# A change to a kernel

A Trainium2 kernel in Tile. Each change is traced through the code before it is run; then its result is given, and at the end why.

## The inputs

From the reference program:

~~~python
D_MODEL = 1024
BATCH = 1
SEQ = 128
DEPTH = 2
DEC_BATCH = 1
DEC_SEQ = 512
PAST_LEN = 256
GRID_W = 64
EPS = 1e-6
N_EVEN = (DEPTH + 1) // 2
N_ODD = DEPTH // 2
SSD_HEADS = 16
SSD_HEAD_DIM = 64
D_SSD = SSD_HEADS * SSD_HEAD_DIM
SSD_GROUPS = 2
SSD_STATE = 64
SSD_CONV_W = 4
SSD_CHUNK = 128
SSD_CONV_CH = D_SSD + 2 * SSD_GROUPS * SSD_STATE
ATT_HEADS = 8
ATT_HALF_DIM = 64
ATT_V_DIM = 2 * ATT_HALF_DIM
D_ATT = ATT_HEADS * ATT_V_DIM
Q_BLOCK = 128
ROPE_THETA = 10000.0
AXIS_ROT_DIM = ATT_HALF_DIM // 2
D_RNN = 1024
RNN_BLOCKS = 16
RNN_BLOCK_W = D_RNN // RNN_BLOCKS
RNN_CONV_W = 4
RG_C = 8.0
D_FF = 2816
FFN_CONV_W = 3
D_IN_EVEN = D_SSD + SSD_CONV_CH + 2 * SSD_HEADS + 3 * D_ATT
D_IN_ODD = 2 * D_RNN
kernel_name = 'hybrid_ssd_diffattn_rglru_dit_step'
~~~

The reference program's inputs, by name, type and shape:

~~~text
x_prompt: float32 [1, 128, 1024]
x_sample: float32 [1, 512, 1024]
c: float32 [1, 1024]
cache_attn_k: float32 [1, 1, 256, 8, 2, 64]
cache_attn_v: float32 [1, 1, 256, 8, 128]
state_ssd_fwd: float32 [1, 1, 16, 64, 64]
state_ssd_bwd: float32 [1, 1, 16, 64, 64]
state_lru_fwd: float32 [1, 1, 1024]
state_lru_bwd: float32 [1, 1, 1024]
c_ctx: float32 [1024]
w_mod: float32 [2, 1024, 6144]
b_mod: float32 [2, 6144]
norm_mix_g: float32 [2, 1024]
norm_ffn_g: float32 [2, 1024]
ssd_attn_w_in: float32 [1, 1024, 5408]
ssd_conv_w: float32 [1, 4, 1280]
ssd_conv_b: float32 [1, 1280]
ssd_a_log: float32 [1, 2, 16]
ssd_dt_bias: float32 [1, 2, 16]
ssd_d: float32 [1, 16]
ssd_norm_g: float32 [1, 1024]
diff_lambda: float32 [1, 4, 64]
diff_norm_g: float32 [1, 128]
ssd_attn_w_out: float32 [1, 2048, 1024]
lru_w_in: float32 [1, 1024, 2048]
lru_conv_w: float32 [1, 4, 1024]
lru_conv_b: float32 [1, 1024]
lru_wa: float32 [1, 2, 16, 64, 64]
lru_ba: float32 [1, 2, 1024]
lru_wx: float32 [1, 2, 16, 64, 64]
lru_bx: float32 [1, 2, 1024]
lru_lambda: float32 [1, 2, 1024]
lru_w_out: float32 [1, 1024, 1024]
ffn_w_up: float32 [2, 1024, 5632]
ffn_conv_w: float32 [2, 3, 5632]
ffn_conv_b: float32 [2, 5632]
ffn_w_down: float32 [2, 2816, 1024]
final_norm_g: float32 [1024]
~~~

## The kernel

This version passes the check below. Parts that the changes do not touch are left out, as marked.

~~~python
import math
from contextlib import ExitStack
import concourse.bass as bass
import concourse.tile as tile
from concourse import mybir
from concourse._compat import with_exitstack
F32 = mybir.dt.float32
F32R = mybir.dt.float32r
AF = mybir.ActivationFunctionType
OP = mybir.AluOpType
AX = mybir.AxisListType.X
D = 1024
KD = D // 128
NP = 128
NS = 512
GAP = 2
S0 = NP + GAP
NT = S0 + NS
HALF = 322
OFF = 512 - HALF
EPS = 1e-6
D_FF = 2816
NF = D_FF // 128
HEADS = 8
PAST = 256
SWAP16 = list(range(16, 32)) + list(range(16))
CHUNKS = [(0, NP)] + [(S0 + 128 * i, S0 + 128 * (i + 1)) for i in range(NS // 128)]
STREAMS = ((0, slice(0, NP)), (1, slice(S0, NT)))
HALVES = ((0, HALF), (HALF, NT))
FF_CHUNKS = (5, 5, 4, 4, 4)
class Core:
    pass
class Weights:
    def __init__(self, nc, pool, items):
        self.nc, self.pool, self.items = nc, pool, items
        self.loaded = self.parted = self.next = 0
        self.raw, self.parts = {}, {}
        self.n_raw, self.n_part = 3, 3
    def pump(self):
        while self.loaded < len(self.items) and self.loaded < self.parted + self.n_raw:
            ap, kt, w = self.items[self.loaded]
            t = self.pool.tile([128, 8, 128], F32, name="wraw", tag="wraw", bufs=self.n_raw)[:, :kt, :w]
            self.nc.sync.dma_start(t, ap.rearrange("(k p) c -> p k c", p=128))
            self.raw[self.loaded] = t
            self.loaded += 1
    def ahead(self):
        self.pump()
        while self.parted < len(self.items) and self.parted < self.next + self.n_part:
            ap, kt, w = self.items[self.parted]
            raw = self.raw.pop(self.parted)
            hi = self.pool.tile([128, 8, 128], F32R, name="whi", tag="whi", bufs=self.n_part)[:, :kt, :w]
            lo = self.pool.tile([128, 8, 128], F32R, name="wlo", tag="wlo", bufs=self.n_part)[:, :kt, :w]
            self.nc.scalar.copy(hi, raw)
            self.nc.gpsimd.tensor_sub(lo, raw, hi.bitcast(F32))
            self.parts[self.parted] = (hi, lo)
            self.parted += 1
            self.pump()
    def get(self):
        if self.next >= self.parted:
            self.ahead()
        p = self.parts.pop(self.next)
        self.next += 1
        return p
class Mods:
    def __init__(self, nc, pool, todo):
        self.nc, self.pool, self.todo = nc, pool, todo
        self.loaded = self.next = 0
        self.raw = {}
        self.bufs = 2
        self.late = None
    def pump(self, pool=None, n=None):
        bufs = n or self.bufs
        while self.loaded < len(self.todo) and self.loaded < self.next + bufs:
            t = (pool or self.pool).tile([128, 1024], F32, name="mraw", tag="mraw", bufs=bufs)
            self.nc.sync.dma_start(t, self.todo[self.loaded][0])
            self.raw[self.loaded] = t
            self.loaded += 1
    def flush(self):
        if self.late:
            f, self.late = self.late, None
            f()
    def step(self):
        self.flush()
        if self.next < len(self.todo):
            self.todo[self.next][1](self.raw.pop(self.next))
            self.next += 1
            self.pump()
@with_exitstack
def tile_hybrid_step(ctx: ExitStack, tc: tile.TileContext, a, o):
    nc = tc.nc
    k = Core()
    k.nc = nc
    ctx.enter_context(tc.manual_schedule())
    PSUM = bass.MemoryType.PSUM
    const = ctx.enter_context(tc.tile_pool(name="const", bufs=1))
    keep = ctx.enter_context(tc.tile_pool(name="keep", bufs=1))
    wpool = ctx.enter_context(tc.tile_pool(name="weights", bufs=1))
    dpool = ctx.enter_context(tc.tile_pool(name="scratch", bufs=1, space=bass.MemoryType.DRAM))
    ident = const.tile([128, 128], F32, name="ident")
    tri = const.tile([128, 2, 128], F32, name="tri")
    ones = const.tile([128, 128], F32, name="ones")
    zeros = const.tile([128, 32], F32, name="zeros")
    expo = const.tile([128, 8], F32, name="expo")
    X = keep.tile([128, KD, NT], F32, name="X")
    hhi = [keep.tile([128, NT], F32R, name=f"hhi{i}") for i in range(KD)]
    hlo = [keep.tile([128, NT], F32R, name=f"hlo{i}") for i in range(KD)]
    k.sq = keep.tile([128, NT], F32, name="sq")
    PAR = []
    def rows(name, ap, n):
        PAR.append((name, ap, n))
    def vec(ap):
        return ap.rearrange("(r c) -> r c", c=128)
# ... lines 113 to 138 left out
    PC = const.tile([128, nblk * 128], F32, name="PC")
    pcol = {}
    def par(name, i=0, n=1):
        return PC[:, pcol[name] + i:pcol[name] + i + n]
    nc.sync.dma_start(ident, a["k_const"][:, 0:128])
# ... lines 144 to 147 left out
    for t in hhi + hlo:
        nc.scalar.copy(t[:, NP:S0], zeros[:, :GAP])
    modc = [const.tile([128, 2, 48], F32, name=f"modc{l}") for l in range(2)]
    acol = [[const.tile([128, 2, KD], F32, name=f"acol{l}{w}") for w in range(2)] for l in range(2)]
    scp = const.tile([128, KD, 32], F32, name="scp")
    acc_pool = ctx.enter_context(tc.tile_pool(name="acc", bufs=1))
    def fma(out, in0, scalar, in1, op0=OP.mult, op1=OP.add, **kw):
        nc.vector.scalar_tensor_tensor(out, in0, scalar, in1, op0=op0, op1=op1, **kw)
    def make_mod(l, part, kt):
        def run(raw):
            m = small()
            for j in range(4):
                nc.tensor.matmul(m[32 * j:32 * j + 32, :256], scp[:, kt, :], raw[:, j * 256:(j + 1) * 256],
                                 start=True, stop=True)
            if kt == 0:
                k.macc = acc_pool.tile([128, 256], F32, name="macc", tag="macc", bufs=2)
                nc.vector.tensor_copy(k.macc, m[:, :256])
                return
            nc.vector.tensor_add(k.macc, k.macc, m[:, :256])
            if kt == KD - 1:
                M.late = lambda acc=k.macc: finish(acc)
        def finish(acc):
            t2 = small()
            for t in range(2):
                nc.tensor.transpose(t2[:, 128 * t:128 * t + 128], acc[:, 128 * t:128 * t + 128], ident)
            tv = t2[:, :256].rearrange("p (t j r) -> p j t r", t=2, j=4)
            bv = par(f"b_mod{l}", 8 * part, 8).rearrange("p (j t) -> p j t", t=2)
            for s in range(2):
                nc.vector.tensor_add(modc[l][:, s, 8 * part:8 * part + 8].rearrange("p (j t) -> p j t", t=2),
                                     tv[:, :, :, 1 - s], bv)
            if part in (1, 4):
                g = par(("g_mix" if part == 1 else "g_ffn") + str(l), 0, KD)
                for s in range(2):
                    fma(acol[l][part // 4][:, s], modc[l][:, s, 8 * part:8 * part + 8], 1.0, g,
                        op0=OP.add, op1=OP.mult)
        return run
    items = []
    def add_w(ap, r0, kt, c0, w=128):
        items.append((ap[r0:r0 + 128 * kt, c0:c0 + w], kt, w))
    todo = [(a["w_mod"][l, kt * 128:(kt + 1) * 128, part * 1024:(part + 1) * 1024], make_mod(l, part, kt))
            for l in range(2) for part in range(6) for kt in range(KD)]
    mctx = ExitStack()
    M = Mods(nc, mctx.enter_context(tc.tile_pool(name="maps", bufs=1, side="right")), todo)
    w_in = a["ssd_attn_w_in"][0]
    w_out = a["ssd_attn_w_out"][0]
    add_w(w_in, 0, 8, 2048)
    add_w(w_in, 0, 8, 2176)
    add_w(w_in, 0, 8, 2304, 32)
    plan = [("x", 0), ("x", 4), ("x", 1), ("x", 5), ("z", 0), ("z", 4), ("x", 2), ("x", 6), ("z", 1), ("z", 5),
            ("x", 3), ("x", 7), ("z", 2), ("z", 6), ("z", 3), ("z", 7)]
    for what, t in plan:
        add_w(w_in, 0, 8, (1024 if what == "x" else 0) + 128 * t)
    for h in range(HEADS):
        for b in (2336, 3360, 4384):
            add_w(w_in, 0, 8, b + 128 * h)
    for half in range(2):
        for n in range(8):
            add_w(w_out, 1024 * half, 8, 128 * n)
    def early(c):
        return FF_CHUNKS[c] - 1 if 0 < c < len(FF_CHUNKS) - 1 else FF_CHUNKS[c]
    def ffn_items(l):
        up, dn = a["ffn_w_up"][l], a["ffn_w_down"][l]
        base = 0
        starts = []
        for n in FF_CHUNKS:
            starts.append(base)
            base += n
        def ups(c, j0, j1):
            for j in range(starts[c] + j0, starts[c] + j1):
                add_w(up, 0, 8, 128 * j)
                add_w(up, 0, 8, D_FF + 128 * j)
        def downs(c):
            for n in range(8):
                add_w(dn, 128 * starts[c], FF_CHUNKS[c], 128 * n)
        for c, n in enumerate(FF_CHUNKS):
            ups(c, 0, early(c))
            if c:
                downs(c - 1)
            ups(c, early(c), n)
        downs(len(FF_CHUNKS) - 1)
        return starts
    ffn_starts = ffn_items(0)
    lw_in, lw_out = a["lru_w_in"][0], a["lru_w_out"][0]
    for t in range(-2, 8):
        if t >= 0:
            add_w(lw_in, 0, 8, 128 * t)
        if t < 6:
            add_w(lw_in, 0, 8, 1024 + 128 * (t + 2))
    for n in range(8):
        add_w(lw_out, 0, 8, 128 * n)
    ffn_items(1)
    W = Weights(nc, wpool, items)
    k.bg = []
    def tick(n=1):
        for e in list(k.bg):
            e[1] -= n
            while e[1] <= 0:
                try:
                    e[1] += next(e[0])
                except StopIteration:
                    k.bg.remove(e)
                    break
    def spawn(gen):
        e = [gen, 0]
        k.bg.append(e)
        return e
    def until(cond):
        while not cond():
            assert k.bg
            tick(1)
    def drain(*es):
        until(lambda: not any(e in k.bg for e in es))
    def mm3(ps, w, x, c0, c1, p0, start, stop):
        (whi, wlo), (xhi, xlo) = w, x
        nc.tensor.matmul(ps[:whi.shape[-1], p0:p0 + c1 - c0], whi, xhi[:, c0:c1], start=start, stop=False)
        nc.tensor.matmul(ps[:whi.shape[-1], p0:p0 + c1 - c0], whi, xlo[:, c0:c1], start=False, stop=False)
        nc.tensor.matmul(ps[:whi.shape[-1], p0:p0 + c1 - c0], wlo, xhi[:, c0:c1], start=False, stop=stop)
    def wk(w, kt):
        return w[0][:, kt], w[1][:, kt]
    def wide():
        return k.psum.tile([128, 1024], F32, name="wide", tag=k.wide_tag, bufs=k.wide_bufs)
    def gemm(xs, n=1):
        W.ahead()
        ws, ps = [], []
        for _ in range(n):
            ws.append(W.get())
            ps.append(wide())
        for kt, x in enumerate(xs):
            for w, p in zip(ws, ps):
                for c0, c1 in HALVES:
                    mm3(p, wk(w, kt), x, c0, c1, OFF + c0, kt == 0, kt == len(xs) - 1)
                tick(2)
        M.step()
        W.ahead()
        return [p[:, OFF:OFF + NT] for p in ps]
    H = list(zip(hhi, hlo))
    def split_into(pair, src, n0=0, n1=NT, lo_eng=None):
        hi, lo = pair
        nc.scalar.copy(hi[:, n0:n1], src)
        (lo_eng or nc.vector).tensor_sub(lo[:, n0:n1], src, hi[:, n0:n1].bitcast(F32))
    def conv(pool, ps, cw, cb, ntaps, t, nt, tag, bufs):
        out = pool.tile([128, NT], F32, name=tag, tag=tag, bufs=bufs)
        conv_into(out, ps, cw, cb, ntaps, t, nt)
        return out
    def conv_into(out, ps, cw, cb, ntaps, t, nt):
        left = ntaps // 2
        nc.scalar.activation(out, ps, AF.Identity, scale=par(cw, left * nt + t), bias=par(cb, t))
        for j in range(ntaps):
            s = j - left
            if s < 0:
                fma(out[:, -s:], ps[:, :NT + s], par(cw, j * nt + t), out[:, -s:])
            elif s > 0:
                fma(out[:, :NT - s], ps[:, s:], par(cw, j * nt + t), out[:, :NT - s])
    def square_acc(src, first):
        if first:
            nc.scalar.activation(k.sq, src, AF.Square)
        else:
            t = k.tmp.tile([128, NT], F32, name="sqt", tag=k.sq_tag, bufs=k.n_sqt)
            nc.scalar.activation(t, src, AF.Square)
            nc.vector.tensor_add(k.sq, k.sq, t)
    def mtile(tag=None):
        if tag is None:
            tag = k.m_tags.pop(0)
            k.m_tags.append(tag)
        return k.psum.tile([128, 512], F32, name="mt", tag=tag, bufs=1)
    def small():
        return mtile("m" if k.wide_tag == "s" else None)
    def rstd_cols():
        m = mtile()
        for c, (c0, c1) in enumerate(CHUNKS):
            nc.tensor.matmul(m[:, 16 * c:16 * c + 16], k.sq[:, c0:c1], ones[:, :16], start=True, stop=True)
        v = acc_pool.tile([128, 5], F32, name="msq", tag="msq", bufs=2)
        nc.vector.tensor_scalar(v, m[:, 0:80:16], 1.0 / D, EPS, op0=OP.mult, op1=OP.add)
        r = acc_pool.tile([128, 5], F32, name="rstd", tag="rstd", bufs=2)
        nc.gpsimd.tensor_tensor(r, v, expo[:, :5], op=OP.pow)
        return r
    def rstd_rows():
        r = rstd_cols()
        if k.wide_tag == "s":
            w = wide()
            rs, rp = w[:, 512:], w[:, :512]
        else:
            rs, rp = mtile(), mtile()
        for c in range(5):
            out = rp[:, :128] if c == 0 else rs[:, 128 * (c - 1):128 * c]
            nc.tensor.matmul(out, r[:, c:c + 1].to_broadcast([128, 128]), ident, start=True, stop=True)
        return rp[:, :128], rs
    def normed(src, A, B):
        rr = rstd_rows()
        ts = {}
        def low(kt):
            t = ts.pop(kt)
            if kt % 2 or not B:
                (nc.gpsimd if kt % 2 else nc.vector).tensor_sub(hlo[kt], t, hhi[kt].bitcast(F32))
                return
            for s, cols in STREAMS:
                fma(hlo[kt][:, cols], t[:, cols], B(s, kt), hhi[kt][:, cols].bitcast(F32), op0=OP.add, op1=OP.subtract)
        for kt in range(KD):
            t = ts[kt] = k.tmp.tile([128, NT], F32, name="sqt", tag=k.sq_tag, bufs=k.n_sqt)
# ... lines 347 to 359 left out
    def modulated(l, which):
        normed(X, lambda s, kt: acol[l][which][:, s, kt:kt + 1],
               lambda s, kt: modc[l][:, s, 24 * which + kt:24 * which + kt + 1])
    def add_gated(ps, n, l, part):
        for s, cols in STREAMS:
            fma(X[:, n, cols], ps[:, cols], modc[l][:, s, 8 * part + n:8 * part + n + 1], X[:, n, cols])
    k.n_sqt, k.sq_tag = 3, "sqt"
    def psum_plan(pool, narrow):
        k.psum = pool
        k.m_tags = ["m", "o"]
        k.wide_tag, k.wide_bufs = ("s", 2) if narrow else ("g", 3)
    sctx = ExitStack()
    def small_loads():
        pool = sctx.enter_context(tc.tile_pool(name="state", bufs=1, side="right"))
        dtb = pool.tile([128, 32], F32, name="dtb")
        nega = pool.tile([128, 32], F32, name="nega")
        dcol = pool.tile([128, 8], F32, name="dcol")
        def bcast(ap, n):
            return bass.AP(tensor=ap.tensor, offset=ap.offset, ap=[[0, 128], [1, n]])
# ... lines 379 to 385 left out
        for d, nm in enumerate(("state_ssd_fwd", "state_ssd_bwd")):
            t = pool.tile([128, 4, 2, 64], F32, name=f"ends{d}")
# ... lines 388 to 391 left out
    with ExitStack() as st:
        psum_plan(st.enter_context(tc.tile_pool(name="ps0", bufs=1, space=PSUM)), False)
        pool = k.tmp = st.enter_context(tc.tile_pool(name="p0", bufs=1))
        xt = pool.tile([128, 5, D], F32, name="xt")
# ... lines 396 to 399 left out
        prow = [pool.tile([128, 128], F32, name=f"prow{i}") for i in range(nblk)]
        if total % 128:
            nc.gpsimd.memset(prow[-1], 0.0)
        at = 0
# ... lines 404 to 415 left out
        for b in range(nblk):
# ... lines 417 to 419 left out
            if b == 0:
                th = pool.tile([128, 16], F32, name="th")
                nc.scalar.activation(th, PC[:, 0:16], AF.Tanh, scale=0.5)
                nc.vector.memset(scp, 0.0)
                s2 = pool.tile([128, 16], F32, name="s2")
# ... lines 425 to 438 left out
    xd = dpool.tile([128, KD, NT], F32, name="xd")
    nc.scalar.dma_start(xd, X)
    def softplus(pool, out, x, sign, n):
        t = pool.tile([128, 4, n], F32, name="sp", tag="xw", bufs=1)
        ax, e, z, p = [t[:, i] for i in range(4)]
        nc.scalar.activation(ax, x, AF.Abs)
        nc.scalar.activation(e, ax, AF.Exp, scale=-1.0)
# ... lines 446 to 452 left out
        fma(p, p, 1.0, z, op0=OP.add, op1=OP.mult)
        nc.vector.tensor_scalar(e, x, float(sign), 0.0, op0=OP.mult, op1=OP.max)
        fma(out, p, 2.0, e, op0=OP.mult, op1=OP.add)
    def half_unit(xs, evac):
        W.ahead()
        w = W.get()
        for c0, c1 in HALVES:
            ps = k.psum.tile([128, 512], F32, name="gh", tag="g", bufs=2)
            for kt, x in enumerate(xs):
                mm3(ps, wk(w, kt), x, c0, c1, 0, kt == 0, kt == len(xs) - 1)
                tick(1)
            evac(ps[:, :c1 - c0], c0, c1)
        M.step()
        W.ahead()
    lam_init = 0.8 - 0.6 * math.exp(0.0)
    def to_tokens(T, src, t):
        g = wide()
        for c, (c0, c1) in enumerate(CHUNKS):
            nc.tensor.transpose(g[:, 128 * c:128 * c + 128], src[:, c0:c1], ident)
        nc.scalar.copy(T[:, :, 128 * t:128 * t + 128], g[:, :640].rearrange("p (c f) -> p c f", c=5))
    def ssd(ctx2):
        pool = k.tmp = ctx2.enter_context(tc.tile_pool(name="ssd", bufs=1))
# ... lines 475 to 478 left out
        ps = gemm(H, 2)
        BT = conv(pool, ps[0], "ssd_cw", "ssd_cb", 4, 8, 10, "E", 4)
        CT = conv(pool, ps[1], "ssd_cw", "ssd_cb", 4, 9, 10, "CT", 1)
        nc.scalar.activation(BT, BT, AF.Silu)
        nc.scalar.activation(CT, CT, AF.Silu)
        dtT = pool.tile([32, NT], F32, name="dtT", tag="dtT")
        def dt_out(p, c0, c1):
            nc.scalar.copy(dtT[:, c0:c1], p[:32])
        half_unit(H, dt_out)
        dt = pool.tile([128, 160], F32, name="dt")
        acs = pool.tile([128, 160], F32, name="acs")
        wst = pool.tile([128, 160], F32, name="wst")
        cd = pool.tile([128, 5, 2, 8], F32, name="cd")
        Btok = pool.tile([128, 5, 128], F32, name="Btok")
        CBm = pool.tile([128, 5, 2, 2, 128], F32, name="CBm")
        acsT = pool.tile([32, 640], F32, name="acsT", tag="dtT")
        ad = dpool.tile([32, 640], F32, name="ad")
        xtk, zt, Ms, Cs = {}, {}, {}, {}
        k.y_done = 0
        def col(v, c, d, t, h):
            i = 32 * c + 16 * d + 2 * t + h
            return v[:, i:i + 1]
        def prep():
# ... lines 502 to 504 left out
            x = pool.tile([128, 160], F32, name="dA")
# ... lines 506 to 547 left out
        def heads(t, d, n, part, c0, nt):
            src = ad[16 * d + 2 * t:16 * d + 2 * t + 2, c0:]
            nc.sync.dma_start(part, bass.AP(tensor=src.tensor, offset=src.offset, ap=[[0, n], [640, 2], [1, nt]]))
        def mask_terms():
# ... lines 552 to 554 left out
            def load(t):
                es = []
                for d in range(2):
                    e = pool.tile([128, 2, 640], F32, name="E", tag="E", bufs=4)
                    heads(t, d, 128, e, 0, 640)
                    es.append(e)
                pend[t] = es
            load(order[0])
            for i, t in enumerate(order):
# ... lines 564 to 582 left out
                if i % 2 == 0:
# ... lines 584 to 586 left out
                    for d in range(2):
                        q = pool.tile([128, 2, 512], F32, name="Cs", tag="Cs", bufs=2)
# ... lines 589 to 596 left out
                mm = Ms[t] = pool.tile([128, 2, 640], F32, name="M", tag="M", bufs=2)
                nc.gpsimd.tensor_add(mm, es[0], es[1])
                yield 3
        def y_terms():
            for i in range(4):
# ... lines 602 to 604 left out
                S = [[None] * 5, [None] * 5]
                ms = []
                for d in range(2):
                    xw = pool.tile([128, 2, 5, 2, 64], F32, name="xw", tag="xw", bufs=1)
# ... lines 609 to 620 left out
                    fin = pool.tile([128, 128], F32, name="fin", tag="fin", bufs=2)
# ... lines 622 to 626 left out
                    s = S[d][cs[1]] = pool.tile([128, 128], F32, name="S", tag="S", bufs=12)
                    nc.vector.tensor_copy(s, m2[:, :128])
                    nc.scalar.copy(ends[d][:, i], m2[:, 128:256].rearrange("p (g n) -> p g n", g=2))
                    for n in range(1, 4):
                        c, c2 = cs[n], (cs[n] + 1 if d == 0 else cs[n] - 1)
                        s = S[d][c2] = pool.tile([128, 128], F32, name="S", tag="S", bufs=12)
# ... lines 633 to 667 left out
        jobs = [spawn(mask_terms()), spawn(y_terms())]
        n_x = n_z = 0
        late = None
        def tokens(t):
            g = wide()
            for c, (c0, c1) in enumerate(CHUNKS):
                nc.tensor.transpose(g[:, 128 * c:128 * c + 128], X[:, t, c0:c1], ident)
            x = pool.tile([128, 5, 128], F32, name="xtk", tag="xtk", bufs=4)
            nc.scalar.copy(x, g[:, :640].rearrange("p (c f) -> p c f", c=5))
            xtk[t] = x
        for what, t in plan:
# ... lines 679 to 684 left out
            else:
                until(lambda: k.z_done >= n_z - 1)
                z = pool.tile([128, NT], F32, name="zt", tag="zt", bufs=2)
                def z_out(p, c0, c1):
                    nc.scalar.activation(z[:, c0:c1], p, AF.Silu)
# ... lines 690 to 703 left out
    def attention(ctx2, OT):
        pool = k.tmp = ctx2.enter_context(tc.tile_pool(name="att", bufs=1))
        k.n_sqt = 2
        k.m_tags = ["m"]
        rope = pool.tile([128, 2, NS], F32, name="rope")
        nc.sync.dma_start(rope, a["k_rope"].rearrange("p (a t) -> p a t", a=2))
        lp = pool.tile([128, 4, 64], F32, name="lp")
        d = a["diff_lambda"]
        nc.gpsimd.dma_start(lp, bass.AP(tensor=d.tensor, offset=d.offset, ap=[[0, 128], [64, 4], [1, 64]]))
        lv = pool.tile([128, 2], F32, name="lv")
        ls = pool.tile([128, 64], F32, name="ls")
# ... lines 715 to 717 left out
        nlam = pool.tile([128, 1], F32, name="nlam")
        nc.vector.tensor_sub(nlam, lv[:, 1:2], lv[:, 0:1])
        nc.vector.tensor_scalar(nlam, nlam, -lam_init, None, op0=OP.add)
        subg = pool.tile([128, 1], F32, name="subg")
        nc.vector.tensor_scalar(subg, par("diff_g"), 1.0 - lam_init, None, op0=OP.mult)
        def rope_split(f, nm):
            sw = pool.tile([128, NS], F32, name="sw", tag="sw", bufs=2)
            nc.vector.stream_shuffle(sw, f, SWAP16)
            nc.gpsimd.tensor_mul(sw, sw, rope[:, 1])
            nc.vector.tensor_mul(f, f, rope[:, 0])
            nc.vector.tensor_add(f, f, sw)
            hi = pool.tile([128, NS], F32R, name=nm + "hi", tag=nm + "hi", bufs=2)
            lo = pool.tile([128, NS], F32R, name=nm + "lo", tag=nm + "lo", bufs=2)
            split_into((hi, lo), f, 0, NS)
            return hi, lo
        def project(h):
            st = Core()
            pk = pool.tile([128, 2, 128], F32, name="pk", tag="pk", bufs=2)
            st.pv = pool.tile([128, 2, 128], F32, name="pv", tag="pv", bufs=2)
            nc.gpsimd.dma_start(pk, a["cache_attn_k"][0, 0, :, h].rearrange("(i p) c d -> p i (c d)", p=128))
            nc.gpsimd.dma_start(st.pv, a["cache_attn_v"][0, 0, :, h].rearrange("(i p) e -> p i e", p=128))
            for nm in "qk":
                f = pool.tile([128, NS], F32, name="f", tag="f", bufs=2)
                fp = pool.tile([128, NP], F32, name="fp" + nm, tag="fp" + nm, bufs=2)
                def out(p, c0, c1):
                    if c0 == 0:
                        nc.scalar.copy(fp, p[:, :NP])
                        nc.scalar.copy(f[:, :c1 - S0], p[:, S0:c1])
                    else:
                        nc.scalar.copy(f[:, c0 - S0:], p)
# ... lines 748 to 750 left out
                if nm == "k":
# ... lines 752 to 755 left out
                    hi = pool.tile([128, PAST], F32R, name="pkhi", tag="pkhi", bufs=2)
                    lo = pool.tile([128, PAST], F32R, name="pklo", tag="pklo", bufs=2)
                    split_into((hi, lo), m[:, :PAST], 0, PAST)
                    nk = pool.tile([128, 128], F32, name="nk", tag="nk", bufs=2)
# ... lines 760 to 762 left out
            f = pool.tile([128, NT], F32, name="vf", tag=k.sq_tag, bufs=k.n_sqt)
            def outv(p, c0, c1):
                nc.scalar.copy(f[:, c0:c1], p)
            half_unit(H, outv)
            st.v = pool.tile([128, 5, 128], F32, name="v", tag="v", bufs=2)
# ... lines 768 to 776 left out
        def softmax_part(s, p, mx, sm):
            nc.vector.reduce_max(mx, s, axis=AX)
            nc.vector.tensor_scalar(mx, mx, -0.125, None, op0=OP.mult)
            nc.scalar.activation(p, s, AF.Exp, bias=mx, scale=0.125, accum_out=sm)
        def soften(p, sm, n):
            r = pool.tile([128, 2], F32, name="rs", tag="rs", bufs=2)
            nc.vector.reciprocal(r, sm)
            nc.vector.tensor_mul(r[:, 1:2], r[:, 1:2], nlam)
            nc.vector.tensor_scalar(p[0][:, :n], p[0][:, :n], r[:, 0:1], None, op0=OP.mult)
            fma(p[0][:, :n], p[1][:, :n], r[:, 1:2], p[0][:, :n])
        def stats():
            return [pool.tile([128, 2], F32, name=n, tag=n, bufs=2) for n in ("mx", "sm")]
        def scores(u, c):
# ... lines 790 to 805 left out
            p = pool.tile([128, NS + PAST], F32, name="p", tag="p", bufs=4)
# ... lines 807 to 810 left out
        def flip(u):
            n = 6 if u[1] < 4 else 1
            s = wide()
            for i in range(n):
                nc.tensor.transpose(s[:, 128 * i:128 * i + 128], u[3][:, 128 * i:128 * i + 128], ident)
            pt = pool.tile([128, 6, 128], F32, name="pt", tag="pt", bufs=2)
            u.append(pt)
            ptf = pt.rearrange("p a b -> p (a b)")
            h = 64 * n
            nc.scalar.copy(ptf[:, :h], s[:, :h])
            nc.vector.tensor_copy(ptf[:, h:2 * h], s[:, h:2 * h])
        def values(u):
            st, j, pt = sts[u[0]], u[1], u[5]
            if j in (0, 4):
                st.o = k.psum.tile([128, 512], F32, name="oo", tag="o", bufs=1)
            if j == 4:
                nc.tensor.matmul(st.o[:, :128], pt[:, 0], st.v[:, 0], start=True, stop=True)
                return
            for i in range(6):
                v = st.v[:, 1 + i] if i < 4 else st.pv[:, i - 4]
                nc.tensor.matmul(st.o[:, 128 * j:128 * j + 128], pt[:, i], v, start=i == 0, stop=i == 5)
        def normalize(src, n):
            w = 128 * n
            sq = pool.tile([128, 512], F32, name="osq", tag="sw", bufs=2)
            v = pool.tile([128, 4], F32, name="ov", tag="ov", bufs=2)
            on = pool.tile([128, 512], F32, name="on", tag="on", bufs=1)
# ... lines 837 to 844 left out
        def place(on, n, dst):
            m = mtile()
            for j in range(n):
                nc.tensor.transpose(m[:, 128 * j:128 * j + 128], on[:, 128 * j:128 * j + 128], ident)
            nc.scalar.activation(dst, m[:, :128 * n], AF.Copy, scale=subg)
# ... lines 850 to 881 left out
        for n in range(KD):
            nc.scalar.dma_start(X[:, n], xd[:, n])
        def residual(n, last):
            def out(p, c0, c1):
                for s, cols in STREAMS:
                    b0, b1 = max(c0, cols.start), min(c1, cols.stop)
                    if b0 < b1:
                        fma(X[:, n, b0:b1], p[:, b0 - c0:b1 - c0], modc[0][:, s, 16 + n:17 + n], X[:, n, b0:b1])
            half_unit(H, out)
            if last:
                square_acc(X[:, n], n == 0)
# ... lines 893 to 901 left out
    with ExitStack() as ev:
        psum_plan(ev.enter_context(tc.tile_pool(name="ps1", bufs=1, space=PSUM)), True)
        with ExitStack() as c2:
            ssd(c2)
        evp = ev.enter_context(tc.tile_pool(name="ev", bufs=1))
        OT = evp.tile([128, KD, NT], F32, name="OT")
        with ExitStack() as c2:
            attention(c2, OT)
    def ffn(l, final=None):
        with ExitStack() as st:
            psum_plan(st.enter_context(tc.tile_pool(name=f"psf{l}", bufs=1, space=PSUM)), False)
            pool = k.tmp = st.enter_context(tc.tile_pool(name=f"ffn{l}", bufs=1))
            modulated(l, 1)
            hid, vals = {}, {}
            def up_out(j, gate, ps):
                c = conv(pool, ps, f"ffn_cw{l}", f"ffn_cb{l}", 3, j + NF * gate, 2 * NF, "gc" if gate else "vc", 2)
                if not gate:
                    vals[j] = c
                    return
                nc.scalar.activation(c, c, AF.Silu)
                nc.vector.tensor_mul(c, c, vals.pop(j))
                hi = pool.tile([128, NT], F32R, name="hidh", tag="hidh", bufs=9)
                lo = pool.tile([128, NT], F32R, name="hidl", tag="hidl", bufs=9)
                split_into((hi, lo), c)
                hid[j] = (hi, lo)
            ups = [(j, g) for c, n in enumerate(FF_CHUNKS) for j in range(ffn_starts[c], ffn_starts[c] + n)
                   for g in range(2)]
            def up(n):
                js = [ups.pop(0) for _ in range(n)]
                for (j, g), ps in zip(js, gemm(H, n)):
                    up_out(j, g, ps)
            def down(c, last):
                xs = [hid.pop(j) for j in range(ffn_starts[c], ffn_starts[c] + FF_CHUNKS[c])]
                for n in range(8):
                    ps = gemm(xs, 1)[0]
                    for s, cols in STREAMS:
                        fma(X[:, n, cols], ps[:, cols], modc[l][:, s, 40 + n:41 + n], X[:, n, cols])
                    if last:
                        square_acc(X[:, n], n == 0)
                        if final:
                            final(n)
# ... lines 943 to 946 left out
            for c in range(1, nch):
# ... lines 948 to 950 left out
                for _ in range(2 * (FF_CHUNKS[c] - early(c))):
                    up(1)
            down(nch - 1, True)
            if final:
                final(None)
    def odd():
        with ExitStack() as st:
            psum_plan(st.enter_context(tc.tile_pool(name="psl", bufs=1, space=PSUM)), False)
            pool = k.tmp = st.enter_context(tc.tile_pool(name="lru", bufs=1))
            k.n_sqt, k.sq_tag = 4, "t0"
            bd = [pool.tile([128, 2, 2, 128], F32, name=f"bd{i}") for i in range(2)]
            for b in bd:
                nc.gpsimd.memset(b, 0.0)
            cols = pool.tile([128, 6, 2, 8], F32, name="lcols")
            cb = [cols[:, i].rearrange("p d t -> p (d t)") for i in range(6)]
            hba, hbx, s2, s4 = range(4)
            nc.vector.tensor_scalar(cb[hba], par("lru_ba", 0, 16), 0.5, None, op0=OP.mult)
            nc.vector.tensor_scalar(cb[hbx], par("lru_bx", 0, 16), 0.5, None, op0=OP.mult)
            softplus(pool, cb[4], par("lru_lam", 0, 16), -1, 16)
            nc.vector.tensor_scalar(cb[s2], cb[4], -2.0, None, op0=OP.mult)
            nc.vector.tensor_scalar(cb[s4], cb[4], -4.0, None, op0=OP.mult)
            last = pool.tile([128, 2, 8], F32, name="last")
            def col(i, d, t):
                return cols[:, i, d, t:t + 1]
            def gates_in(t):
                b = bd[t % 2]
                for i, nm in enumerate(("lru_wa", "lru_wx")):
                    for s in range(2):
                        r = slice(64 * s, 64 * s + 64)
                        nc.sync.dma_start(b[r, :, i, r], a[nm][0, :, 2 * t + s].rearrange("d k j -> k d j"))
            def tmp(tag, bufs=1):
                return pool.tile([128, NT], F32, name=tag, tag=tag, bufs=bufs)
            xrs, gys, mids = {}, {}, {}
            def recur(t, ps):
                xr = conv(pool, ps, "lru_cw", "lru_cb", 4, t, 8, "xr", 2)
                xp = (pool.tile([128, NT], F32R, name="xh", tag="xh", bufs=2),
                      pool.tile([128, NT], F32R, name="xl", tag="xl", bufs=2))
                split_into(xp, xr)
                b = bd[t % 2]
                bh = pool.tile([128, 2, 2, 128], F32R, name="bh", tag="bh", bufs=2)
                bl = pool.tile([128, 2, 2, 128], F32R, name="bl", tag="bl", bufs=2)
                nc.scalar.copy(bh, b)
                nc.gpsimd.tensor_sub(bl, b, bh.bitcast(F32))
                if t < 6:
                    gates_in(t + 2)
                xrs[t] = xr, xp, bh, bl
            def gates():
                for t in range(8):
                    while t not in xrs:
                        yield 1
                    xr, xp, bh, bl = xrs.pop(t)
                    if t == 0:
                        yield 10
                    hs = []
                    for d in range(2):
                        T = []
                        for i in range(2):
                            ps = wide()
                            for c0, c1 in HALVES:
                                mm3(ps, (bh[:, d, i], bl[:, d, i]), xp, c0, c1, OFF + c0, True, True)
                            v = tmp("t%d" % i, 4)
                            nc.scalar.activation(v, ps[:, OFF:OFF + NT], AF.Tanh, scale=0.5,
                                                 bias=col(hba if i == 0 else hbx, d, t))
                            T.append(v)
                        t1, t2 = T
                        inv, e = tmp("inv", 2), tmp("e", 4)
                        nc.scalar.activation(inv, t1, AF.Exp, scale=col(s4, d, t), bias=col(s4, d, t))
                        nc.scalar.activation(t1, t1, AF.Tanh, scale=col(s2, d, t), bias=col(s2, d, t))
                        yield 5
                        fma(t2, t2, 1.0, xr, op0=OP.add, op1=OP.mult)
                        nc.vector.tensor_scalar(inv, inv, 0.5, 0.5, op0=OP.mult, op1=OP.add)
                        fma(e, t1, 1.0, inv, op0=OP.subtract, op1=OP.mult)
                        fma(inv, e, 2.0, inv, op0=OP.add, op1=OP.mult)
                        nc.gpsimd.tensor_mul(t2, t2, inv)
                        fma(e, t1, 1.0, inv, op0=OP.add, op1=OP.mult)
                        hs.append((t1, t2, e))
                        if d == 0:
                            yield 11
                    mids[t] = hs
                    k.gated = t + 1
                    yield 8
            def scans():
                for t in range(8):
                    while t not in mids:
                        yield 1
                    hs = mids.pop(t)
                    for t1, t2, e in hs:
                        nc.scalar.activation(t1, t1, AF.Sqrt, scale=-1.0)
                    for d, (t1, t2, e) in enumerate(hs):
                        nc.gpsimd.tensor_mul(t2, t2, t1)
                        nc.gpsimd.memset(e[:, NP:S0], 0.0)
                        nc.gpsimd.memset(t2[:, NP:S0], 0.0)
                    yield 6
                    for d, (t1, t2, e) in enumerate(hs):
                        if d == 0:
                            nc.vector.tensor_copy(t2[:, S0 - 1:S0], par("h0", t))
                            nc.vector.tensor_tensor_scan(t1, e, t2, 0.0, op0=OP.mult, op1=OP.add)
                            nc.vector.tensor_copy(last[:, 0, t:t + 1], t1[:, NP - 1:NP])
                        else:
                            nc.vector.tensor_tensor_scan(t1[:, ::-1], e[:, ::-1], t2[:, ::-1], par("h1", t),
                                                         op0=OP.mult, op1=OP.add)
                            nc.vector.tensor_copy(last[:, 1, t:t + 1], t1[:, 0:1])
                        yield 1
                    out = [h[0] for h in hs]
                    nc.gpsimd.tensor_add(out[0], out[0], out[1])
                    yield 5
                    while t not in gys:
                        yield 1
                    fma(gys[t], out[0], 0.5, gys[t], op0=OP.mult, op1=OP.mult)
            def gelu(t, ps):
                g = tmp("gy", 8)
                nc.scalar.activation(g, ps, AF.Square)
                c = math.sqrt(2 / math.pi)
                nc.vector.tensor_scalar(g, g, c * 0.044715, c, op0=OP.mult, op1=OP.add)
                nc.vector.tensor_mul(g, g, ps)
                nc.scalar.activation(g, g, AF.Tanh)
                fma(g, g, 1.0, ps, op0=OP.add, op1=OP.mult)
                gys[t] = g
            gates_in(0)
            gates_in(1)
            modulated(1, 0)
            jobs = [spawn(scans()), spawn(gates())]
            for t, ps in enumerate(gemm(H, 2)):
                recur(t, ps)
            for t in range(8):
                gelu(t, gemm(H, 1)[0])
                if t < 6:
                    ps = gemm(H, 1)[0]
                    until(lambda: k.gated > t)
                    recur(t + 2, ps)
            for t in range(7):
                split_into(H[t], gys[t])
            drain(*jobs)
            split_into(H[7], gys[7])
            n = 0
            for m in (3, 1, 1, 1, 1, 1):
                for ps in gemm(H, m):
                    add_gated(ps, n, 1, 2)
                    square_acc(X[:, n], n == 0)
                    n += 1
            m = mtile()
            nc.tensor.transpose(m[:16, :128], last.rearrange("p d t -> p (d t)"), ident)
            lt = pool.tile([16, 128], F32, name="lt")
            nc.vector.tensor_copy(lt, m[:16, :128])
            for d, nm in enumerate(("new_lru_fwd", "new_lru_bwd")):
                nc.scalar.dma_start(o[nm][0, 0].rearrange("(t c) -> t c", c=128), lt[8 * d:8 * d + 8])
            k.n_sqt, k.sq_tag = 3, "sqt"
    ffn(0)
    while M.next < len(todo):
        M.step()
    M.flush()
    mctx.close()
    odd()
    with ExitStack() as fin:
        fp = fin.enter_context(tc.tile_pool(name="fin", bufs=1, side="right"))
        yt = fp.tile([128, 5, D], F32, name="yt")
        wait = []
        def final(n):
            if wait:
                to_tokens(yt, wait[0][1], wait.pop(0)[0])
            if n is None:
                r = rstd_cols()
                for c in range(5):
                    v = yt[:, c]
                    if c % 2:
                        nc.scalar.activation(v, v, AF.Copy, scale=r[:, c:c + 1])
                    else:
                        nc.vector.tensor_scalar(v, v, r[:, c:c + 1], None, op0=OP.mult)
                    dst = o["y_prompt"][0] if c == 0 else o["y_sample"][0, 128 * (c - 1):128 * c]
                    nc.sync.dma_start(dst, v)
                return
            xg = k.tmp.tile([128, NT], F32, name="xg", tag=k.sq_tag, bufs=k.n_sqt)
            nc.scalar.activation(xg, X[:, n], AF.Copy, scale=par("g_fin", n))
            wait.append((n, xg))
        ffn(1, final)
_INS = ["x_prompt", "x_sample", "c", "cache_attn_k", "cache_attn_v", "state_ssd_fwd", "state_ssd_bwd",
# ... lines 1127 to 1131 left out
_OUTS = [("y_prompt", (1, 128, 1024)), ("y_sample", (1, 512, 1024)), ("new_attn_k", (1, 1, 128, 8, 2, 64)),
         ("new_attn_v", (1, 1, 128, 8, 128)), ("new_ssd_fwd", (1, 1, 16, 64, 64)),
         ("new_ssd_bwd", (1, 1, 16, 64, 64)), ("new_lru_fwd", (1, 1, 1024)), ("new_lru_bwd", (1, 1, 1024))]
def _tables():
    import numpy as np
    i = np.arange(128)
    const = np.concatenate([np.eye(128), i[:, None] <= i[None, :], i[:, None] >= i[None, :]], 1).astype(np.float32)
# ... lines 1139 to 1141 left out
    for p in range(128):
        d = p % 64
        pos = (t // 64 if d < 32 else t % 64).astype(np.float32)
        ang = (pos * freqs[d % 16]).astype(np.float32)
        rope[p, 0] = np.cos(ang)
        rope[p, 1] = np.sin(ang) * (-1.0 if d % 32 < 16 else 1.0)
    return {"k_const": const, "k_rope": rope.reshape(128, 2 * NS)}
def kernel(**inputs):
    import numpy as _np
    import concourse.bacc as _bacc
    import concourse.tile as _tile
    from concourse import mybir as _mybir
    from concourse.bass_utils import run_bass_kernel_spmd as _run
    nc = _bacc.Bacc("TRN2", target_bir_lowering=False, num_devices=1)
    arrays, args, outs = {}, {}, {}
    given = {n: _np.ascontiguousarray(inputs[n]) for n in _INS}
    given.update(_tables())
    for name, x in given.items():
        arrays[f"in_{name}_dram"] = x
        args[name] = nc.dram_tensor(f"in_{name}_dram", x.shape, _mybir.dt.from_np(x.dtype), kind="ExternalInput").ap()
    for name, shape in _OUTS:
        outs[name] = nc.dram_tensor(f"out_{name}_dram", shape, F32, kind="ExternalOutput").ap()
# ... lines 1164 to 1168 left out
~~~

## The check

Each version is built for the chip and then run in the instruction-level simulator with its race detector on. The run must end, and the outputs must be finite and agree with the reference within bounds. A version can fail by a data race, a semaphore race, a deadlock, NaN or inf, wrong values, a read of memory that it has not written, or a refusal by the build. The simulator fills memory that was never written with NaN and refuses most reads of bytes that still belong to an earlier tile. Tile gives a tile its slot at its first write; tiles of one tag take their slots in the order in which the code first writes them, while other ready work may be reordered; a deadlock over slots is found when the kernel is built. The race detector takes semaphore waits and drains, with what follows from them, as order. Queue order serves between TensorE's matmuls and transposes, except in the row-tile case below; on another engine it does not order a compute instruction's write after an earlier compute instruction's read, whatever the distance. It also counts as data races, when nothing orders them, two engines on one PSUM bank and 32-partition quadrant, reads included; two matmuls from different row tiles of one tiling mode into one bank and quadrant; and two Pool instructions in which different Q7 cores both read or both write the same 16 partitions, the cores being counted from each operand's start partition. A wait on an engine's compute instruction covers its earlier compute instructions. Most reads of SBUF or PSUM bytes last written under another tensor's name are refused, padding included.

## Change 1, to the kernel above

~~~diff
--- before.py
+++ after.py
@@ -1,3 +1,4 @@
+import heapq
 import math
 from contextlib import ExitStack
 import concourse.bass as bass
@@ -28,6 +29,7 @@
 STREAMS = ((0, slice(0, NP)), (1, slice(S0, NT)))
 HALVES = ((0, HALF), (HALF, NT))
 FF_CHUNKS = (5, 5, 4, 4, 4)
+LRU = (11, 14, 30, 21, 37, 45, 51, 58)
 class Core:
     pass
 class Weights:
@@ -228,17 +230,21 @@
         return starts
     ffn_starts = ffn_items(0)
     lw_in, lw_out = a["lru_w_in"][0], a["lru_w_out"][0]
-    for t in range(-2, 8):
-        if t >= 0:
-            add_w(lw_in, 0, 8, 128 * t)
-        if t < 6:
-            add_w(lw_in, 0, 8, 1024 + 128 * (t + 2))
+    for t in range(8):
+        add_w(lw_in, 0, 8, 1024 + 128 * t)
+        add_w(lw_in, 0, 8, 128 * t)
     for n in range(8):
         add_w(lw_out, 0, 8, 128 * n)
     ffn_items(1)
     W = Weights(nc, wpool, items)
-    k.bg = []
+    k.bg, k.events, k.clock, k.count = [], [], 0, 0
+    def after(n, f):
+        heapq.heappush(k.events, (k.clock + n, k.count, f))
+        k.count += 1
     def tick(n=1):
+        k.clock += n
+        while k.events and k.events[0][0] <= k.clock:
+            heapq.heappop(k.events)[2]()
         for e in list(k.bg):
             e[1] -= n
             while e[1] <= 0:
@@ -253,7 +259,7 @@
         return e
     def until(cond):
         while not cond():
-            assert k.bg
+            assert k.bg or k.events
             tick(1)
     def drain(*es):
         until(lambda: not any(e in k.bg for e in es))
@@ -980,107 +986,99 @@
                         nc.sync.dma_start(b[r, :, i, r], a[nm][0, :, 2 * t + s].rearrange("d k j -> k d j"))
             def tmp(tag, bufs=1):
                 return pool.tile([128, NT], F32, name=tag, tag=tag, bufs=bufs)
-            xrs, gys, mids = {}, {}, {}
+            gys = {}
             def recur(t, ps):
-                xr = conv(pool, ps, "lru_cw", "lru_cb", 4, t, 8, "xr", 2)
-                xp = (pool.tile([128, NT], F32R, name="xh", tag="xh", bufs=2),
-                      pool.tile([128, NT], F32R, name="xl", tag="xl", bufs=2))
-                split_into(xp, xr)
-                b = bd[t % 2]
-                bh = pool.tile([128, 2, 2, 128], F32R, name="bh", tag="bh", bufs=2)
-                bl = pool.tile([128, 2, 2, 128], F32R, name="bl", tag="bl", bufs=2)
-                nc.scalar.copy(bh, b)
-                nc.gpsimd.tensor_sub(bl, b, bh.bitcast(F32))
-                if t < 6:
-                    gates_in(t + 2)
-                xrs[t] = xr, xp, bh, bl
-            def gates():
-                for t in range(8):
-                    while t not in xrs:
-                        yield 1
-                    xr, xp, bh, bl = xrs.pop(t)
-                    if t == 0:
-                        yield 10
-                    hs = []
-                    for d in range(2):
-                        T = []
-                        for i in range(2):
-                            ps = wide()
-                            for c0, c1 in HALVES:
-                                mm3(ps, (bh[:, d, i], bl[:, d, i]), xp, c0, c1, OFF + c0, True, True)
-                            v = tmp("t%d" % i, 4)
-                            nc.scalar.activation(v, ps[:, OFF:OFF + NT], AF.Tanh, scale=0.5,
-                                                 bias=col(hba if i == 0 else hbx, d, t))
-                            T.append(v)
-                        t1, t2 = T
-                        inv, e = tmp("inv", 2), tmp("e", 4)
-                        nc.scalar.activation(inv, t1, AF.Exp, scale=col(s4, d, t), bias=col(s4, d, t))
-                        nc.scalar.activation(t1, t1, AF.Tanh, scale=col(s2, d, t), bias=col(s2, d, t))
-                        yield 5
-                        fma(t2, t2, 1.0, xr, op0=OP.add, op1=OP.mult)
-                        nc.vector.tensor_scalar(inv, inv, 0.5, 0.5, op0=OP.mult, op1=OP.add)
-                        fma(e, t1, 1.0, inv, op0=OP.subtract, op1=OP.mult)
-                        fma(inv, e, 2.0, inv, op0=OP.add, op1=OP.mult)
-                        nc.gpsimd.tensor_mul(t2, t2, inv)
-                        fma(e, t1, 1.0, inv, op0=OP.add, op1=OP.mult)
-                        hs.append((t1, t2, e))
-                        if d == 0:
-                            yield 11
-                    mids[t] = hs
-                    k.gated = t + 1
-                    yield 8
-            def scans():
-                for t in range(8):
-                    while t not in mids:
-                        yield 1
-                    hs = mids.pop(t)
-                    for t1, t2, e in hs:
+                xr = conv(pool, ps, "lru_cw", "lru_cb", 4, t, 8, "xr", 3)
+                v = Core()
+                def parts():
+                    v.xp = (pool.tile([128, NT], F32R, name="xh", tag="xh", bufs=2),
+                            pool.tile([128, NT], F32R, name="xl", tag="xl", bufs=2))
+                    split_into(v.xp, xr)
+                    b = bd[t % 2]
+                    v.bh = pool.tile([128, 2, 2, 128], F32R, name="bh", tag="bh", bufs=2)
+                    v.bl = pool.tile([128, 2, 2, 128], F32R, name="bl", tag="bl", bufs=2)
+                    nc.scalar.copy(v.bh, b)
+                    nc.gpsimd.tensor_sub(v.bl, b, v.bh.bitcast(F32))
+                    if t < 6:
+                        gates_in(t + 2)
+                hs = []
+                def product(d, i):
+                    if i == 0:
+                        hs.append([])
+                    w = tmp("t%d" % i, 4)
+                    hs[d].append(w)
+                    for c0, c1 in HALVES:
+                        ps = mtile()
+                        mm3(ps, (v.bh[:, d, i], v.bl[:, d, i]), v.xp, c0, c1, 0, True, True)
+                        nc.scalar.activation(w[:, c0:c1], ps[:, :c1 - c0], AF.Tanh, scale=0.5,
+                                             bias=col(hba if i == 0 else hbx, d, t))
+                def decay(d):
+                    t1 = hs[d][0]
+                    inv, e = tmp("inv", 2), tmp("e", 4)
+                    nc.scalar.activation(inv, t1, AF.Exp, scale=col(s4, d, t), bias=col(s4, d, t))
+                    nc.scalar.activation(t1, t1, AF.Tanh, scale=col(s2, d, t), bias=col(s2, d, t))
+                    hs[d] += [inv, e]
+                def forms(d):
+                    t1, t2, inv, e = hs[d]
+                    fma(t2, t2, 1.0, xr, op0=OP.add, op1=OP.mult)
+                    nc.vector.tensor_scalar(inv, inv, 0.5, 0.5, op0=OP.mult, op1=OP.add)
+                    fma(e, t1, 1.0, inv, op0=OP.subtract, op1=OP.mult)
+                    fma(inv, e, 2.0, inv, op0=OP.add, op1=OP.mult)
+                    nc.gpsimd.tensor_mul(t2, t2, inv)
+                    fma(e, t1, 1.0, inv, op0=OP.add, op1=OP.mult)
+                def roots():
+                    for t1, t2, inv, e in hs:
                         nc.scalar.activation(t1, t1, AF.Sqrt, scale=-1.0)
-                    for d, (t1, t2, e) in enumerate(hs):
+                    for t1, t2, inv, e in hs:
                         nc.gpsimd.tensor_mul(t2, t2, t1)
                         nc.gpsimd.memset(e[:, NP:S0], 0.0)
                         nc.gpsimd.memset(t2[:, NP:S0], 0.0)
-                    yield 6
-                    for d, (t1, t2, e) in enumerate(hs):
-                        if d == 0:
-                            nc.vector.tensor_copy(t2[:, S0 - 1:S0], par("h0", t))
-                            nc.vector.tensor_tensor_scan(t1, e, t2, 0.0, op0=OP.mult, op1=OP.add)
-                            nc.vector.tensor_copy(last[:, 0, t:t + 1], t1[:, NP - 1:NP])
-                        else:
-                            nc.vector.tensor_tensor_scan(t1[:, ::-1], e[:, ::-1], t2[:, ::-1], par("h1", t),
-                                                         op0=OP.mult, op1=OP.add)
-                            nc.vector.tensor_copy(last[:, 1, t:t + 1], t1[:, 0:1])
-                        yield 1
-                    out = [h[0] for h in hs]
-                    nc.gpsimd.tensor_add(out[0], out[0], out[1])
-                    yield 5
-                    while t not in gys:
-                        yield 1
-                    fma(gys[t], out[0], 0.5, gys[t], op0=OP.mult, op1=OP.mult)
+                def scan(d):
+                    t1, t2, inv, e = hs[d]
+                    if d == 0:
+                        nc.vector.tensor_copy(t2[:, S0 - 1:S0], par("h0", t))
+                        nc.vector.tensor_tensor_scan(t1, e, t2, 0.0, op0=OP.mult, op1=OP.add)
+                        nc.vector.tensor_copy(last[:, 0, t:t + 1], t1[:, NP - 1:NP])
+                        return
+                    nc.vector.tensor_tensor_scan(t1[:, ::-1], e[:, ::-1], t2[:, ::-1], par("h1", t),
+                                                 op0=OP.mult, op1=OP.add)
+                    nc.vector.tensor_copy(last[:, 1, t:t + 1], t1[:, 0:1])
+                    nc.gpsimd.tensor_add(hs[0][0], hs[0][0], t1)
+                def gated():
+                    fma(gys[t], hs[0][0], 0.5, gys[t], op0=OP.mult, op1=OP.mult)
+                    k.scanned = t + 1
+                after(LRU[0], parts)
+                for d in range(2):
+                    at = LRU[1 + d]
+                    after(at, lambda d=d: product(d, 0))
+                    after(at + 1, lambda d=d: product(d, 1))
+                    after(at + 2, lambda d=d: decay(d))
+                    after(LRU[3 + d], lambda d=d: forms(d))
+                after(LRU[5], roots)
+                after(LRU[6], lambda: scan(0))
+                after(LRU[6], lambda: scan(1))
+                after(LRU[7], gated)
             def gelu(t, ps):
-                g = tmp("gy", 8)
+                g = gys[t] = tmp("gy", 8)
                 nc.scalar.activation(g, ps, AF.Square)
                 c = math.sqrt(2 / math.pi)
                 nc.vector.tensor_scalar(g, g, c * 0.044715, c, op0=OP.mult, op1=OP.add)
                 nc.vector.tensor_mul(g, g, ps)
-                nc.scalar.activation(g, g, AF.Tanh)
-                fma(g, g, 1.0, ps, op0=OP.add, op1=OP.mult)
-                gys[t] = g
+                after(5, lambda: nc.scalar.activation(g, g, AF.Tanh))
+                after(7, lambda: fma(g, g, 1.0, ps, op0=OP.add, op1=OP.mult))
             gates_in(0)
             gates_in(1)
             modulated(1, 0)
-            jobs = [spawn(scans()), spawn(gates())]
-            for t, ps in enumerate(gemm(H, 2)):
-                recur(t, ps)
-            for t in range(8):
+            p0, p1 = gemm(H, 2)
+            recur(0, p0)
+            gelu(0, p1)
+            for t in range(1, 8):
+                recur(t, gemm(H, 1)[0])
                 gelu(t, gemm(H, 1)[0])
-                if t < 6:
-                    ps = gemm(H, 1)[0]
-                    until(lambda: k.gated > t)
-                    recur(t + 2, ps)
+            until(lambda: k.scanned > 6)
             for t in range(7):
                 split_into(H[t], gys[t])
-            drain(*jobs)
+            until(lambda: not k.events)
             split_into(H[7], gys[7])
             n = 0
             for m in (3, 1, 1, 1, 1, 1):
~~~

### Trace

1. Hunks in order.
   - `import heapq`.
   - The constant `LRU = (11, 14, 30, 21, 37, 45, 51, 58)`.
   - `lw_in` weight order becomes x0, g0, x1, g1 and so on.
   - `k.events`, `k.clock`, `k.count` and `after` are added; `tick` advances the clock and runs due events; `until` asserts `k.bg or k.events`.
   - `recur` absorbs `gates` and `scans`: tag `xr` goes from 2 to 3 buffers, and products move from `wide()` to `mtile()` (tags m and o) per half.
   - `gelu` postpones its Tanh and its last `fma` by 5 and 7 ticks.
   - The driver loop interleaves recur and gelu; the `until` on `k.scanned` and on empty events replaces `drain`.

2. Weight order. Each `W.get()` takes the next item. `p0, p1 = gemm(H, 2)` takes x0 (column 1024) and g0 (column 0). For t=1 the two gemms take x1 and g1; for t=7, x7 and g7. `recur` receives columns from 1024 up and `gelu` the columns from 0, as in the old pairing. `lw_out` follows after 16 items either way. Closed.

3. Clock. In `gemm`, `tick(2)` sits inside `for w, p`, so a one-wide gemm is 8 x 2 = 16 ticks. Let C0 be the clock at `recur(0)`. `gelu(0)` is also at C0. `recur(1)` comes at C0+16, `gelu(1)` at C0+32, `recur(2)` at C0+48 and `recur(3)` at C0+80. Spacing is therefore 16 between t=0 and t=1, and 32 afterwards. The tight pair is the first one.

4. Events relative to C0.
   - t=0: parts 11, products 14 and 15, decay 16, forms 21, products 30 and 31, decay 32, forms 37, roots 45, scans 51, gated 58.
   - t=1: parts 27, products 30 and 31, decay 32, forms 37, products 46 and 47, decay 48, forms 53, roots 61, scans 67, gated 74.
   - t=2: parts 59, products 62 and 63, decay 64, forms 69, and so on.
   Ties go to the smaller `k.count`, which is t=0's. The count is unique, so functions are never compared. A tick of 2 runs several due events but in heap order.

5. Is any slot needed again by a first write that precedes, in the code, the last use of its old tile? That could be a deadlock.
   - `t0`, 4 slots: first writes are t0d0 at 14, t0d1 at 30, t1d0 at 30, t1d1 at 46, then t2d0 at 62 takes t0d0's slot. The last use of that tile is `gated` at 58. 58 < 62. t2d1 at 78 follows the scan at 51; t3d0 at 94 follows gated(1) at 74. Later, t+2 writes at C+78 against C+58.
   - `t1`, 4 slots: t2d0 at 63 after scan 51.
   - `inv`, 2 slots: 16, 32 (t0d1), 32 (t1d0), 48. The third takes the slot freed by forms at 21; the fourth takes the slot freed by forms at 37.
   - `e`, 4 slots: created in `decay` but first written in `forms`; the fifth is at 69, and the first ends at 51.
   The margin for `t0` is narrow but positive.

6. `xr` has 3 slots: `xr(3)` at 80 takes the slot of `xr(0)`, last read by forms at 37. `xh`, `xl`, `bh`, `bl`, with 2 slots each: parts(2) at 59 follows the last product of t=0 at 31; parts(3) at 91 follows t=1's last at 47. `bd[t % 2]` is copied and subtracted in `parts`, then refilled by `gates_in(t + 2)`, and read again by parts(t+2). Tile orders the refill after both reads.

7. PSUM. `psum_plan(..., False)` gives `g` three two-bank slots plus m and o: eight banks. Each half in `product` needs 322 or 320 fp32 columns, within the 512 of a bank, and starts at column 0. `mm3(..., True, True)` starts only on its first matmul and adds the other two. The Trainium skill's PSUM page says that a starting matmul clears the bits of its whole bank over the quadrants it writes; each half has its own tile, so no open group is cleared. In particular gemm groups left open across `tick` live in the `g` banks and are not touched.

8. Does the delayed read in `gelu` outlast its PSUM slot? `p1` occupies slot 1. The next gemm takes slot 2 and the one after slot 0; slot 1 is written again only at the third, from C0+32, while `fma(g, g, 1.0, ps, ...)` runs at C0+7. For later t the same seven ticks fall inside the following gemm, which writes another slot. `p0` is read at once by `conv`. Closed.

9. Could engines collide on a bank? ACT reads `ps` in Square, DVE in `tensor_mul`, which needs `g` from Square; the last `fma` is DVE again. In `product` only PE writes and ACT reads m or o, and the reuse by a later half waits for ACT through the slot. Tile creates those waits from the accesses, also across the postponed code, since events emit ordinary instructions.

10. Values. `product` appends t1 and t2; `decay` extends to `[t1, t2, inv, e]`, matching the four-way unpacking. `forms` repeats the old six operations. `roots` follows both forms (45 > 37), and the sqrt still comes after all reads of the t1 form in `fma`. The two halves written by ACT cover columns 0 to 642 of w before `decay` reads it. `scan(0)` writes the initial state and `last[:, 0]` before `scan(1)` adds into `hs[0][0]`. `e[:, NP:S0]` and `t2[:, NP:S0]` are cleared before the scans.

11. `gated(t)` uses `gys[t]`: for t≥1 it is created at C+16 and completed at C+23, before C+58. Closures take g, ps, xr and v from their own call; the loop lambdas bind `d=d`. Names hold.

12. Ending. After the loop the clock is C7+16. gated(6) falls at C6+58 = C7+26, so `until(lambda: k.scanned > 6)` ticks 10 times with events pending; `k.scanned` was set long before. It also passes `gelu(7)`'s events at C7+21 and C7+23. All gemms reading the old H have been emitted, so the splits into H[0..6] are sound. `until(lambda: not k.events)` runs t=7 to C7+58, and H[7] is split last. `square_acc`, using tag `t0`, starts only then.

13. Do earlier phases suffer? `k.events` is empty until `odd`, so the part added to `tick` only advances the clock there; afterwards it is empty again. Space: one more `xr` tile adds about 2568 bytes. The lru pool is about 29 x 2568 + 13504 = 87976 bytes, keep 64200, weights 36864, and constants roughly 10000 (the parameter block's size is left out): near 199000 of about 212,800 usable. That leaves over 10 KiB. Operand legality: Pool touches only SBUF, and the fp32r products keep shapes and even column counts.

14. Weighing. No fault has been found. The riskiest new access is the first write of t=2's `t0` tile at C0+62 against gated(0)'s read at C0+58, closed by the 58 in `LRU` and the 14 of the t=2 product after `recur(2)` at C0+48. Forecast: the version should build, finish and match the reference; what remains is the left-out lines and unseen space totals.

Verdict before the run: it passes the check (chance of passing: 92 in 100).

### Result

The version passed the check.

## Why change 1 passed

A near version deadlocked:

~~~text
DeadlockException: Deadlock detected!
Tile t0_13056 (needed by I-13061, InstActivation from kernel.py::1015) is waiting for a slot of tag 't0' (without tag= or offset=, a tile's tag is its name) of pool 'lru' (bufs=4); all of that tag's slots are held by t0_12791, t0_12901, t0_12912, t0_13045.
Tile wraw_13107 (needed by I-13108, InstDMACopy from kernel.py::45) is waiting for a slot of tag 'wraw' (without tag= or offset=, a tile's tag is its name) of pool 'weights' (bufs=3); all of that tag's slots are held by wraw_12729, wraw_12832, wraw_12963.
[cut]
~~~

From that version to this one:

~~~diff
--- before.py
+++ after.py
@@ -231,9 +231,7 @@
     ffn_starts = ffn_items(0)
     lw_in, lw_out = a["lru_w_in"][0], a["lru_w_out"][0]
-    for t in range(-2, 8):
-        if t >= 0:
-            add_w(lw_in, 0, 8, 128 * t)
-        if t < 6:
-            add_w(lw_in, 0, 8, 1024 + 128 * (t + 2))
+    for t in range(8):
+        add_w(lw_in, 0, 8, 1024 + 128 * t)
+        add_w(lw_in, 0, 8, 128 * t)
     for n in range(8):
         add_w(lw_out, 0, 8, 128 * n)
@@ -1074,9 +1072,8 @@
             p0, p1 = gemm(H, 2)
             recur(0, p0)
-            after(15, lambda: recur(1, p1))
-            for t in range(8):
+            gelu(0, p1)
+            for t in range(1, 8):
+                recur(t, gemm(H, 1)[0])
                 gelu(t, gemm(H, 1)[0])
-                if t < 6:
-                    recur(t + 2, gemm(H, 1)[0])
             until(lambda: k.scanned > 6)
             for t in range(7):
~~~

The tightest place is tag `t0`, made by `tmp("t%d" % i, 4)`: four slots, one per direction, so `recur(2)` needs a tile of `recur(0)` back. The second is last read in `scan(1)`, due 51 ticks after `recur(0)`, and the first by `gated`, due at 58; product(0, 0) of t=2 first writes the fifth tile 14 ticks after `recur(2)`.

In this version `recur(1)` follows one gemm (16 ticks) and `recur(2)` follows two more (48). The fifth write is at 62, so the code emits the last uses at 51 and 58 before it. Later pairs are 64 ticks apart: 78 against 58.

In the near version `after(15, lambda: recur(1, p1))` and `recur(t + 2, gemm(H, 1)[0])` put `recur(2)` at 32 and the fifth write at 46, 5 ticks before that scan and 12 before that `gated`. The message fits: `gemm` ticks by 2, so `after(15, ...)` fires at 16 and the four earlier first writes fall at 14, 30, 30 and 46, the last one ahead of the fifth by its smaller `k.count`; `t0_13056` then waits with all four slots held.

Likely cycle: ACT stops at that Tanh, `gelu(1)` at 48 needs ACT, and its Vector work stands before the scans at 51 and the `gated` fma. The `wraw` wait is likely a consequence.

The rule is in the message: a tile waits until a slot of its tag is released. The order comes from the code.

On a chip. No chip run of this version is shown, and a pass in the simulator leaves that open.

The trace in hindsight. Step 5 decided it: 62 against 58 on `t0`, called narrow but positive; the near run shows 46, ahead of both 51 and 58, deadlocking. Step 5 gives t2d0 the slot of t0d0, but the message asks only for a slot of the tag, and that of t0d1, last read in the scan at 51, would serve as well. Another slip: step 8 says "For later t the same seven ticks fall inside the following gemm"; for t=7 no gemm follows, and they run in `until(lambda: k.scanned > 6)`, as step 12 counts. The 87976 bytes of step 13 recompute. Step 13 rested on the left-out size of the parameter block; the pass settles that it fits in the build.

To carry over. When generators that wait on conditions become events at fixed tick offsets, compare for each rotated tag the tick of the first write that reuses a slot with the tick of the old tile's last use, at the closest spacing the driver loop gives.
